# A change to a kernel

A Trainium2 kernel in raw Bass. Each change is traced through the code before it is run; then its result is given, and at the end why.

## The inputs

From the reference program:

~~~python
D_MODEL = 1024
BATCH = 1
SEQ = 1024
DEPTH = 1
DEC_BATCH = 8
DEC_SEQ = 4
PAST_LEN = 512
PAGE_SIZE = 128
H_M = 4
DK_M = 128
DV_M = 128
W_M = H_M * DV_M
H_F = 8
DH_F = 64
W_F = H_F * DH_F
D_FF = -(-8 * D_MODEL // (3 * 256)) * 256
PLE_DIM = 256
CHUNK = 128
Q_BLOCK = 128
EPS = 1e-6
F_SCALE = DH_F ** -0.5
K_SCALE_M = DK_M ** -0.5
SPLIT_SIZES = (W_M, W_M, W_M, W_M, H_M, H_M, W_F, W_F, W_F, H_F, D_MODEL, D_MODEL)
D_IN = sum(SPLIT_SIZES)
kernel_name = 'mlstm_fox_gated_hybrid_step'
_drawn_inputs = setup_inputs
def setup_inputs(seed: int = 0) -> dict:
    key = jax.random.key(seed)
    ks = iter(jax.random.split(key, 48))
    f32 = jnp.float32
    def nrm(shape, scale):
        return jax.random.normal(next(ks), shape, f32) * scale
    n_pages = PAST_LEN // PAGE_SIZE
    n_used = DEC_BATCH * n_pages
    n_pool = n_used + n_used // 4
    page_table = jax.random.permutation(next(ks), n_pool)[:n_used].reshape(DEC_BATCH, n_pages).astype(jnp.int32)
    return {
        'x_prompt': nrm((BATCH, SEQ, D_MODEL), 1.0),
        'x_sample': nrm((DEC_BATCH, DEC_SEQ, D_MODEL), 1.0),
        'p_prompt': nrm((DEPTH, BATCH, SEQ, PLE_DIM), 1.0),
        'p_sample': nrm((DEPTH, DEC_BATCH, DEC_SEQ, PLE_DIM), 1.0),
        'cache_k': nrm((DEPTH, n_pool, PAGE_SIZE, H_F, DH_F), 1.0),
        'cache_v': nrm((DEPTH, n_pool, PAGE_SIZE, H_F, DH_F), 1.0),
        'cache_logf': jax.nn.log_sigmoid(2.5 + nrm((DEPTH, n_pool, PAGE_SIZE, H_F), 1.0)),
        'state_C': nrm((DEPTH, DEC_BATCH, H_M, DK_M, DV_M), 0.1),
        'state_n': nrm((DEPTH, DEC_BATCH, H_M, DK_M), 0.1),
        'state_m': nrm((DEPTH, DEC_BATCH, H_M), 1.0),
        'page_table': page_table,
        'g_mix': 1.0 + nrm((DEPTH, D_MODEL), 0.02),
        'w_in': nrm((DEPTH, D_MODEL, D_IN), D_MODEL ** -0.5),
        'b_mi': nrm((DEPTH, H_M), 0.1),
        'b_mf': jnp.linspace(3.0, 6.0, H_M, dtype=f32)[None, :] + nrm((DEPTH, H_M), 0.1),
        'b_ff': jnp.linspace(1.0, 4.0, H_F, dtype=f32)[None, :] + nrm((DEPTH, H_F), 0.1),
        'g_mh': 1.0 + nrm((DEPTH, H_M, DV_M), 0.02),
        'g_qn': 1.0 + nrm((DEPTH, DH_F), 0.02),
        'g_kn': 1.0 + nrm((DEPTH, DH_F), 0.02),
        'w_pa': nrm((DEPTH, W_M, D_MODEL), W_M ** -0.5),
        'w_pb': nrm((DEPTH, W_F, D_MODEL), W_F ** -0.5),
        'w_out': nrm((DEPTH, D_MODEL, D_MODEL), D_MODEL ** -0.5),
        'g_ffn': 1.0 + nrm((DEPTH, D_MODEL), 0.02),
        'w_gu': nrm((DEPTH, D_MODEL, 2 * D_FF), D_MODEL ** -0.5),
        'w_down': nrm((DEPTH, D_FF, D_MODEL), D_FF ** -0.5),
        'g_ple': 1.0 + nrm((DEPTH, D_MODEL), 0.02),
        'w_ple_gate': nrm((DEPTH, D_MODEL, D_MODEL), D_MODEL ** -0.5),
        'w_ple_proj': nrm((DEPTH, PLE_DIM, D_MODEL), PLE_DIM ** -0.5),
    }
def setup_inputs(seed=0):
    import zlib
    import numpy as np
    out = dict(_drawn_inputs(seed))
    spreads = {}
    factors = {'g_mh': 8.0, 'g_qn': 8.0, 'g_kn': 2.798, 'g_ffn': 4.319, 'g_ple': 8.0}
    for name, (base, spread) in spreads.items():
        noise = np.random.default_rng([zlib.crc32(name.encode()), seed]).standard_normal(out[name].shape)
        drawn = base * np.exp(spread * noise) if base else spread * noise
        out[name] = jnp.asarray(drawn.astype(out[name].dtype))
    for name, factor in factors.items():
        out[name] = (out[name] * factor).astype(out[name].dtype)
    return out
~~~

## The kernel

This version passes the check below. Parts that the changes do not touch are left out, as marked.

~~~python
from contextlib import ExitStack
import concourse.bass as bass
from concourse import mybir
F32 = mybir.dt.float32
F32R = mybir.dt.float32r
BF16 = mybir.dt.bfloat16
I32 = mybir.dt.int32
ALU = mybir.AluOpType
ACT = mybir.ActivationFunctionType
AX = mybir.AxisListType
P = 128
D = 1024
KC = D // P
SEQ = 1024
DB, DS = 8, 4
NS = DB * DS
T = SEQ + NS
NT = 3
TW = T // NT
HT = T // 4
HM, DM = 4, 128
HF, DH = 8, 64
W = 512
NCH = SEQ // P
PAGES, PAGE = 4, 128
# ... lines 26 to 32 left out
OFF_MI, OFF_FQ, OFF_FF, OFF_MO, OFF_GA = 2048, 2056, 3592, 1536, 3600
GW = 96
KB = 1024
def program(nc, a, o):
    ctx = ExitStack()
    with ctx:
        def at(name, kb, shape, dt=F32):
            return nc.alloc_sbuf_tensor_at(name, shape, dt, offset=BASE + kb)
        made = []
        def sem(name):
            made.append(ctx.enter_context(nc.semaphore(name)))
            return made[-1]
        BASE = 16512
        ROOM = 212800
        b01 = [ctx.enter_context(nc.psum_tensor(f"bank{i}", [P, 512], F32)) for i in range(2)]
        PAIR = [ctx.enter_context(nc.psum_tensor(f"pair{i}", [P, 1024], F32)) for i in range(3)]
        BANK = b01 + [PAIR[i][:, j * 512:(j + 1) * 512] for i in range(3) for j in range(2)]
        top = [0]
        def take(name, shape, dt=F32):
            n = 1
            for s in shape[1:]:
                n *= s
            size = (n * (2 if dt == BF16 else 4) + 31) // 32 * 32
            t = at(name, top[0], shape, dt)
            top[0] += size
            return t
        ident = take("ident", [P, P])
        ones = take("ones", [P, P])
        epsc = take("epsc", [P, 1])
# ... lines 62 to 71 left out
        wgl = at("wgl", col_at, [P, KC, GW], F32R)
        gq2 = take("gq2", [P, 2])
        gcol = take("gcol", [P, KC])
        ptb = take("ptb", [1, DB * PAGES], I32)
# ... lines 76 to 78 left out
        acth = take("acth", [P, KC, T], F32R)
        actl = take("actl", [P, KC, T], F32R)
# ... lines 81 to 90 left out
        fwl.append(take("fwl2", [P, KC, P], F32R))
        fout.append(take("fout2", [P, T]))
# ... lines 93 to 100 stand in the diff
        top[0] = phase_base
        gx = take("gx", [GW, T])
# ... lines 103 to 113 left out
        top[0] = attn_base
        wraw = take("wraw", [P, 4, 2, W])
# ... lines 116 to 122 stand in the diff
        top[0] = attn_base
        k_in = take("k_in", [P, NCH + 1, DM])
# ... lines 125 to 139 left out
        dn = at("dn", top[0], [P, SEQ])
# ... lines 141 to 154 left out
        top[0] = attn3_base
# ... lines 156 to 170 left out
        top[0] = max(top[0], attn2_end)
# ... lines 172 to 177 left out
        top[0] = attn3_base
# ... lines 179 to 192 left out
        top[0] = yb_at + PAGES * PAGE * 8
# ... lines 194 to 198 left out
        raw, wha, wla, gs, after = [], [], [], [], []
# ... lines 200 to 211 left out
        top[0] = t_base
# ... lines 213 to 221 left out
        top[0] = attn_consts
# ... lines 223 to 229 left out
        top[0] = acts_base
# ... lines 231 to 249 left out
        top[0] = late
# ... lines 251 to 255 left out
        top[0] = late + 4 * FSZ
# ... lines 257 to 260 left out
        top[0] = attn_consts
# ... lines 262 to 264 left out
        top[0] = ROOM - KC * T * 4
# ... lines 266 to 281 left out
        top[0] = late + 3 * D * 4 + 3 * TW * 4
# ... lines 283 to 287 left out
        top[0] = late + 4 * FSZ
# ... lines 289 to 293 left out
        top[0] = t_base
# ... lines 295 to 298 left out
        top[0] = attn_consts
        rv7 = take("rv7", [P, NT, TW])
        assert top[0] <= attn_consts_end
        def lg_bank(i):
            at = i % 2 * 512 if i < 4 else 0
            return pA[:, at:at + (i + 1) * P]
        def tp_bank(i):
            at = i % 2 * 512 if i < 4 else 0
# ... lines 307 to 322 left out
            def step(self, ins):
                ins.then_inc(self.sem, 1)
                self.k += 1
                self.eng.wait_ge(self.sem, self.base + self.k + (self.g * self.per if self.per else 0))
# ... lines 327 to 331 left out
        consts = sem("consts")
        dve_own = sem("dve_own")
        act_own = sem("act_own")
        pool_own = sem("pool_own")
        pool_own2 = sem("pool_own2")
        x_in = [sem(f"x_in{i}") for i in range(6)]
# ... lines 338 to 343 stand in the diff
        xhi_done = sem("xhi_done")
        xlo_done = sem("xlo_done")
        wg_in = sem("wg_in")
        wg_hi = sem("wg_hi")
        wg_lo = sem("wg_lo")
# ... lines 349 to 356 left out
        w_hi1 = sem("w_hi1")
        w_lo1 = sem("w_lo1")
        unit_mm = sem("unit_mm")
        unit_out = sem("unit_out")
# ... lines 361 to 399 left out
        g_in = sem("g_in")
# ... lines 401 to 417 left out
        pt_in = sem("pt_in")
# ... lines 419 to 526 left out
        y7_done = again("y7_done")
        y7_st = [again(f"y7_st{i}") for i in range(4)]
        spare = again("spare")
# ... lines 530 to 535 stand in the diff
            return o["zA"][q * T:(q + 1) * T, :] if q < 2 else o["v_all"]
        def trows(i):
            return P if i < NCH else NS
        def cut(t):
            return slice(t * TW, (t + 1) * TW)
# ... lines 541 to 556 left out
        def x_form(x, m):
            if x == "t3":
                return t3x[:, 2 * m:2 * m + 2].rearrange("p k (t i) -> p k t i", t=NT)
            first, h = {"b11": (0, 0), "t2": (0, 0), "b12": (0, 1), "t1": (0, 1), "b21": (4, 0), "t4": (4, 0), "b22": (4, 1)}[x]
# ... lines 561 to 589 left out
        def bank_p(n, f, s):
            return BANK[(14 * n + 2 * f + s) % 8][:, 0:HT]
        def bank_first(h, up, s):
            return BANK[(6 + 4 * h + 2 * up + s) % 8][:, 0:HT]
        EVENTS = [("v6", 0), ("v6", 1), ("c11", 0), ("c11", 1), ("v7", 0), ("v7", 1), ("u2", 0), ("w", 0), ("u2", 1), ("w", 1),
                  ("u1", 0), ("u1", 1), ("g2", 0), ("g2", 1)]
        def event(n, what, s):
            return 14 * (n - 1) + EVENTS.index((what, s)) + 1
# ... lines 598 to 608 left out
        @block.sync
        def _(sp):
# ... lines 611 to 619 stand in the diff
            def store_unit(u):
                i = u % XTILES
                rows = trows(i)
# ... lines 623 to 634 stand in the diff
            for u in range(XTILES, 2 * XTILES):
                store_unit(u)
            sp.wait_ge(rows_done, 1)
            RS = o["rows"]
# ... lines 639 to 642 left out
            sp.dma_start(o["m_prompt"][0].rearrange("b h -> h b"), m_row[:, SEQ - 1:SEQ], allow_slow_non_contiguous=True).then_inc(misc_out, 16)
            sp.dma_start(o["m_sample"][0].rearrange("b h -> h b"), m_row[:, SEQ + DS - 1::DS], allow_slow_non_contiguous=True).then_inc(misc_out, 16)
            sp.wait_ge(col_done, 1)
            sp.dma_start(o["logf_prompt"][0, 0].rearrange("(c p) h -> p c h", p=P), col[:, 0:NCH, 64:64 + HF], allow_slow_non_contiguous=True).then_inc(misc_out, 16)
# ... lines 647 to 649 left out
            def load_chunk(n, src):
# ... lines 651 to 654 left out
                sp.dma_start(fraw[j][:], w_v[:, :, src:src + P]).then_inc(fw_in[j], 16)
# ... lines 656 to 660 left out
            for i in range(3):
                sp.wait_ge(unit_st[i], 16 * XTILES)
# ... lines 663 to 710 left out
            def load_qk(g):
                if g:
                    sp.wait_ge(qk_lo, 2 * g)
                rows = slice(g * DH, (g + 1) * DH)
# ... lines 715 to 842 left out
            def store_hidden(n):
                sp.wait_ge(h1_done, 2 * n + 2)
                sp.wait_ge(h2_done, 2 * n + 2)
                rows = o["hf"][n * P:(n + 1) * P, :].rearrange("p (t h i) -> p h t i", t=NT, h=2)
# ... lines 847 to 935 left out
        def _(pool):
            nc.gpsimd.memset(ones[:], 1.0)
            nc.gpsimd.memset(epsc[:], EPS).then_inc(consts, 1)
            nc.gpsimd.memset(wg[:], 0.0)
            nc.gpsimd.memset(gbias[:], 0.0).then_inc(consts, 1)
            def split_group(q, j):
                pool.wait_ge(w_hi1, q * PIECES + j + 1)
                nc.gpsimd.tensor_tensor(wl1[:, q % 2, 2 * j:2 * j + 2, :], wraw[:, j], wh1[:, q % 2, 2 * j:2 * j + 2, :].bitcast(F32),
                                        ALU.subtract).then_inc(w_lo1, 1)
            def split_chunk(n):
# ... lines 946 to 955 stand in the diff
            nc.gpsimd.memset(maskT[:], 0.0).then_inc(pool_own, 1)
            nc.gpsimd.memset(maskS[:], 0.0).then_inc(pool_own, 1)
# ... lines 958 to 965 left out
            nc.gpsimd.affine_select(out=maskS[:], in_=maskS[:], compare_op=ALU.is_ge, fill=NEG, base=0,
                                    pattern=[[1, NS]], channel_multiplier=-1).then_inc(pool_own, 1)
# ... lines 968 to 976 stand in the diff
            begin_phase(pool, 2)
            split_chunk(3)
            split_chunk(4)
            for g in range(HM):
                rB8 = rB[:, 0:SEQ].rearrange("p (c t) -> p c t", t=P)
                pool.wait_ge(rows_in, 48 * g + 48)
                nc.gpsimd.tensor_tensor(rB8, rB8, maskT[:].unsqueeze(1).to_broadcast([P, NCH, P]), ALU.add).then_inc(pool_own, 1)
                pool.wait_ge(pool_own, 6 + g + 1)
                nc.gpsimd.tensor_tensor(rB[0:NS, SEQ:], rB[0:NS, SEQ:], maskS[:], ALU.add)
                pool.wait_ge(gcur_done, g + 1)
                nc.gpsimd.tensor_tensor(rB8, rB8, gcur[:, 0:NCH].unsqueeze(2).to_broadcast([P, NCH, P]), ALU.add).then_inc(rm_done, 1)
# ... lines 988 to 993 left out
            nc.gpsimd.memset(vf[:, :, DH:], 1.0).then_inc(consts, 1)
            def low_q(g, own, value):
                pool.wait_ge(qk_hi, 2 * g + 1)
                pool.wait_ge(own, value)
                nc.gpsimd.tensor_tensor(qst[DH:, g % 2], qd[DH:, :], qst[DH:, g % 2].bitcast(F32), ALU.subtract).then_inc(qk_lo, 1)
                pool.wait_ge(qk_lo, 2 * g + 1)
            def low_k(g):
                pool.wait_ge(qk_hi, 2 * g + 2)
                nc.gpsimd.tensor_tensor(klo[:, g % 2], kd[:], khh[:, g % 2].bitcast(F32), ALU.subtract).then_inc(qk_lo, 1)
# ... lines 1003 to 1009 left out
            pool.wait_ge(pt_in, 16)
# ... lines 1011 to 1082 left out
            def low_weight(n, f):
                pool.wait_ge(wf_hi, weights_before(n) + f + 1)
                nc.gpsimd.tensor_tensor(wfl[:, f].rearrange("p (k n) -> p k n", k=4), weight_form(n, f),
                                        wfh[:, f].rearrange("p (k n) -> p k n", k=4).bitcast(F32), ALU.subtract).then_inc(wf_lo, 1)
            for n in range(1, PAIRS):
# ... lines 1088 to 1095 left out
                nc.gpsimd.tensor_tensor(weight_form(n, 3), a11, a21, ALU.subtract).then_inc(ws_done, 1)
                pool.wait_ge(ws_done, sums + 1)
                nc.gpsimd.tensor_tensor(a21, a21, a22, ALU.add).then_inc(ws_done, 1)
                pool.wait_ge(ws_done, sums + 2)
                nc.gpsimd.tensor_tensor(weight_form(n, 1), a21, a11, ALU.subtract).then_inc(ws_done, 1)
                for f in range(1 if n == 1 else 0, 7):
                    low_weight(n, f)
                    if f == 2:
                        pool.wait_ge(wf_lo, weights_before(n) + 3)
                        nc.gpsimd.tensor_tensor(a12, a12, weight_form(n, 1), ALU.subtract).then_inc(ws_done, 1)
            def add_square7(t, c):
                pool.wait_ge(sqr7, KC * t + c + 1)
                if c == 1:
                    if t == 2:
                        pool.wait_ge(ss7_mm, 1)
                    nc.gpsimd.tensor_tensor(sqs[:, t % 2, :], sqa[:, 0, :], sqa[:, 1, :], ALU.add).then_inc(sq7, 1)
                else:
                    pool.wait_ge(sq7, 7 * t + c - 1)
                    nc.gpsimd.tensor_tensor(sqs[:, t % 2, :], sqs[:, t % 2, :], sqa[:, c % 4, :], ALU.add).then_inc(sq7, 1)
            for n in range(STEPS):
                pool.wait_ge(wd_hi, n + 1)
                nc.gpsimd.tensor_tensor(wdl[n % 3][:], wdr[n % 3][:], wdh[n % 3][:].bitcast(F32), ALU.subtract).then_inc(wd_lo, 1)
                if n >= 8 and n % 4 == 0 and n < 40:
                    j = n // 4 - 2
                    pool.wait_ge(gw_hi, j + 1)
                    nc.gpsimd.tensor_tensor(gwl[:, j], gwr[j % 2][:], gwh[:, j].bitcast(F32), ALU.subtract).then_inc(gw_lo, 1)
                for t, first in ((0, NFF + 3), (1, 2 * NFF + 3)):
                    if first < n < first + KC:
                        add_square7(t, n - first)
            for c in range(1, KC):
                add_square7(2, c)
            end_phase(pool)
        @block.scalar
# ... lines 1129 to 1163 stand in the diff
                act.wait_ge(fw_in[j], 16 * turn)
                before = n - 3 if n < 4 + 3 * HM else n - 2
# ... lines 1166 to 1214 stand in the diff
                    gate_high(u - 20)
            end_phase(act)
            begin_phase(act, 2)
            def gate_out(n, t):
# ... lines 1219 to 1222 left out
                ins = nc.scalar.copy(fout[j][:, cut(t)], BANK[u % 2][:, 0:TW])
                if n >= 4 and (n - 4) % 3 < 2:
                    if t == 0 and n >= 7:
                        act.wait_ge(n2_done, 2 * ((n - 4) // 3 - 1) + j + 1)
                    ins = nc.scalar.activation(sqn[:, j, cut(t)], BANK[u % 2][:, 0:TW], ACT.Square)
# ... lines 1228 to 1232 left out
            def mean_out(g, s):
                act.wait_ge(n2_mm, 6 * g + s + 1)
                nc.scalar.activation(sqn[:, s // 3, cut(s % 3)], pQ[:, 0:TW], ACT.Ln, scale=1.0 / DH, bias=epsc[:]).then_inc(n2_ln, 1)
# ... lines 1236 to 1240 left out
            for g in range(HM):
# ... lines 1242 to 1244 left out
                nc.scalar.activation(nmB[:], nmB[:], ACT.Exp).then_inc(aexp, 1)
# ... lines 1246 to 1250 left out
                nc.scalar.activation(rB[0:NS, SEQ:], rB[0:NS, SEQ:], ACT.Exp, bias=gcur[0:NS, NCH:NCH + 1]).then_inc(e_done, 1)
# ... lines 1252 to 1293 left out
            def high_qk(g, which):
# ... lines 1295 to 1297 left out
                dst, src = ((qst, qd), (khh, kd))[which]
# ... lines 1299 to 1387 left out
            for h in range(HM):
                act.wait_ge(hm_done, h + 1)
                nc.scalar.copy(acth[:, h, :], rvm[:, h, :]).then_inc(hm_hi, 1)
                if h != 1:
                    sigmoid5((5, 0, 6, 7)[h])
            with act.Fori(0, 2) as g:
                for c in range(4):
                    act.wait_ge(g5_in[c % 2], g * 32 + 16 * (c // 2) + 80)
                    nc.scalar.activation(gs[c % 2][:], gs[c % 2][:], ACT.Sigmoid).then_inc(g5_sig, 1)
                    for t in range(NT):
                        act.wait_ge(t_done, g * 12 + 3 * c + t + 1 + 6)
                        act.sem_inc(spare, 1)
                        nc.scalar.copy(th[:, bass.ds(g * 4 + c, 1), t * TW:(t + 1) * TW].rearrange("p a t -> p (a t)"), tmp[:, t, :]).then_inc(t_hi, 1)
            def high_weight(n, f):
# ... lines 1402 to 1410 left out
                nc.scalar.copy(wfh[:, weight_slot(n, f)].rearrange("p (k n) -> p k n", k=4), weight_form(n, f)).then_inc(wf_hi, 1)
            for c in range(KC):
                if c == 1:
                    act.wait_ge(p_in, 16)
                    for k in range(2):
                        nc.scalar.copy(pTh[:, k, :], pin[:, k, :]).then_inc(pt7_hi, 1)
                if c == 2:
                    act.wait_ge(pj_in, 16)
                    for k in range(2):
                        nc.scalar.copy(pjh[:, k, :], pjr[:, k, :]).then_inc(pj_hi, 1)
# ... lines 1421 to 1425 left out
                for t in range(NT):
                    act.wait_ge(x5_done, 3 * c + t + 4)
                    act.wait_ge(sum5, 3 * c + t + 1)
                    nc.scalar.activation(sqt[:, t, :], XR[:, c, cut(t)], ACT.Square).then_inc(sq5, 1)
            for t in range(NT):
                act.wait_ge(ss5_mm, t + 1)
                nc.scalar.activation(rv[t][:], BANK[4 + t][:, 0:TW], ACT.Ln, scale=1.0 / D, bias=epsc[:]).then_inc(act_own, 1)
            for t in range(NT):
                act.wait_ge(act_own, 5 + t + 1)
                nc.scalar.activation(rvB[:, cut(t)], rv[t][:], ACT.Exp, scale=-0.5).then_inc(rv_done, 1)
            def proj_out(u):
                act.wait_ge(pj_mm, u + 1)
                act.wait_ge(pj_st[u % 3], 16 * (u // 3))
                nc.scalar.copy(pjs[:, u % 3, :], bank_proj(u)).then_inc(pj_outa, 1)
            def high_form(x, m):
# ... lines 1441 to 1453 left out
                nc.scalar.copy(split_form(xfh, x, m), x_form(x, m)).then_inc(xf_hi, 1)
# ... lines 1455 to 1481 left out
            def high_down(n):
# ... lines 1483 to 1485 left out
                nc.scalar.copy(wdh[n % 3][:], wdr[n % 3][:]).then_inc(wd_hi, 1)
                act.wait_ge(hb_in[n % 3], 16 * (n // 3 + 1))
                nc.scalar.copy(hbh[n % 3][:], hbr[n % 3][:]).then_inc(hb_hi, 1)
            for n in range(1, PAIRS):
                at_p = products_before(n) + 1
                more = n + 1 < PAIRS
                for s in range(2):
# ... lines 1493 to 1495 left out
                    nc.scalar.copy(s1[:, s], bank_p(n, 0, s)).then_inc(s1_done, 1)
# ... lines 1497 to 1511 left out
            def square7(t, c):
                act.wait_ge(x6_done, KC * t + c + 1)
                x = XR[:, c, cut(t)]
# ... lines 1515 to 1517 left out
                nc.scalar.activation(sqa[:, c % 4, :], x, ACT.Square).then_inc(sqr7, 1)
                nc.scalar.activation(xph[t // 2][:, c, :], x, ACT.Identity, scale=gv[:, HM + KC + c:HM + KC + c + 1]).then_inc(xp_hi, 1)
            def rms7(t):
                act.wait_ge(ss7_mm, t + 1)
                nc.scalar.activation(rv7[:, t], BANK[2 + t // 2][:, 0:TW], ACT.Ln, scale=1.0 / D, bias=epsc[:]).then_inc(act_own, 1)
                act.wait_ge(act_own, 8 + t + 1)
                nc.scalar.activation(rv7[:, t], rv7[:, t], ACT.Exp, scale=-0.5).then_inc(rv7_done, 1)
            def sigmoid7(v):
                act.wait_ge(pgn, v + 1)
                nc.scalar.activation(gn[:, v % 2], gn[:, v % 2], ACT.Sigmoid).then_inc(sg7, 1)
            for n in range(STEPS):
                if n >= 2:
                    high_down(n)
                if n >= 7 and (n - 7) % 4 == 0 and n < 39:
                    j = (n - 7) // 4
                    act.wait_ge(gw_in[j % 2], 16 * (j // 2 + 1))
                    nc.scalar.copy(gwh[:, j], gwr[j % 2][:]).then_inc(gw_hi, 1)
# ... lines 1535 to 1539 left out
                for t, first in ((0, NFF + 3), (1, 2 * NFF + 3)):
                    if first <= n < first + KC:
                        square7(t, n - first)
# ... lines 1543 to 1550 left out
            for v in range(2 * KC, 3 * KC):
                sigmoid7(v)
            end_phase(act)
# ... lines 1554 to 1579 stand in the diff
            own.step(nc.vector.memset(rr[:], 0.0))
            nc.vector.memset(keep[:, 0:SEQ:P], 0.0)
            own.step(nc.vector.memset(keep[:, SEQ::DS], 0.0))
            for t in range(NT):
                ins = nc.vector.tensor_scalar(gx[:, t * TW:(t + 1) * TW], BANK[5 + t][0:GW, 0:TW], gbias[:, 0:1], None, ALU.add)
            ins.then_inc(gate_x, 1)
            dve.wait_ge(gate_l, 1)
            own.step(nc.vector.scalar_tensor_tensor(out=glf[:], in0=gx[:], scalar=0.0, in1=gt[:], op0=ALU.min, op1=ALU.subtract))
            own.step(nc.vector.tensor_copy(mlf[:], glf[32:32 + HM, :]))
            own.step(nc.vector.tensor_tensor_scan(b_row, keep[:], mlf[:], 0.0, ALU.mult, ALU.add))
            own.step(nc.vector.tensor_tensor(rr[0:HM, :], gx[0:HM, :], b_row, ALU.subtract))
            own.step(nc.vector.tensor_copy(lfm[:], mlf[:]))
            own.step(nc.vector.tensor_copy(igm[:], gx[0:HM, :]))
            own.step(nc.vector.tensor_tensor(smt[:], mlf[:, SEQ::DS], sm[:], ALU.add))
            own.step(nc.vector.tensor_tensor(igm[:, SEQ::DS], smt[:], gx[0:HM, SEQ::DS], ALU.max))
            own.step(nc.vector.memset(lfm[:, SEQ::DS], NEG))
            own.step(nc.vector.tensor_tensor_scan(m_row[:], lfm[:], igm[:], 0.0, ALU.add, ALU.max))
            own.step(nc.vector.memset(ms_row[:, 0:P], 0.0))
            own.step(nc.vector.tensor_copy(ms_row[:, P:SEQ].rearrange("h (c t) -> h c t", t=P),
                                           m_row[:, P - 1:SEQ - 1:P].unsqueeze(2).to_broadcast([HM, NCH - 1, P])))
# ... lines 1600 to 1613 left out
            nc.vector.tensor_copy(col[0:NS, 8, :], BANK[4][0:NS, 3 * GW:4 * GW]).then_inc(col_done, 1)
            end_phase(dve)
            begin_phase(dve, 2)
            dve.wait_ge(g_in, 64)
# ... lines 1618 to 1685 left out
            def bias3(g, i):
# ... lines 1687 to 1692 left out
                own.step(nc.vector.tensor_tensor_reduce(out=lg[:, i % 2, 0:(i + 1) * P], in0=lg_bank(i), in1=nF[:, g % 2, 0:(i + 1) * P],
                                               scale=1.0, scalar=-3.0e38, op0=ALU.add, op1=ALU.max,
# ... lines 1695 to 1943 left out
            def residual(t):
                if t == 0:
                    dve.wait_ge(xr2_in, 16 * KC)
                for c in range(KC):
                    dve.wait_ge(dn_mm, KC * t + c + 1)
                    nc.vector.tensor_tensor(XR[:, c, cut(t)], XR[:, c, cut(t)], bank_down(c), ALU.add).then_inc(x6_done, 1)
            def low_ple(t, c):
                dve.wait_ge(xp_hi, KC * t + c + 1)
                nc.vector.scalar_tensor_tensor(out=xpl[t // 2][:, c, :], in0=XR[:, c, cut(t)], scalar=gv[:, HM + KC + c:HM + KC + c + 1],
                                               in1=xph[t // 2][:, c, :].bitcast(F32), op0=ALU.mult, op1=ALU.subtract).then_inc(xp_lo, 1)
            def out7(v):
# ... lines 1955 to 1959 left out
                nc.vector.tensor_tensor(gn[:, v % 2], bank_gate(v), rv7[:, t], ALU.mult).then_inc(pgn, 1)
# ... lines 1961 to 1965 left out
                nc.vector.tensor_tensor(yq[:, v % 4, :], gn[:, v % 2], XR[:, c, cut(t)], ALU.add).then_inc(y7_done, 1)
            for n in range(STEPS):
# ... lines 1968 to 1974 left out
                for t, first in ((0, NFF + 4), (1, 2 * NFF + 4)):
                    if first <= n < first + KC:
                        low_ple(t, n - first)
# ... lines 1978 to 1984 left out
                out7(v)
            end_phase(dve)
# ... lines 1987 to 2025 stand in the diff
                        for k in range(KC):
                            for w, x in ((wgh, acth), (wgh, actl), (wgl, acth)):
                                ins = nc.tensor.matmul(BANK[5 + t][0:GW, 0:TW], w[:, k, :], x[:, k, cut(t)],
# ... lines 2029 to 2031 left out
                unit(u)
            pe.wait_ge(consts, 3)
            for u in range(2 * XTILES, 3 * XTILES):
                if u == 2 * XTILES + 2:
                    pe.wait_ge(rows_done, 1)
                    for i in range(XTILES):
                        bank, c = (3, i) if i < 5 else (4, i - 5)
                        rows = trows(i)
                        ins = nc.tensor.transpose(BANK[bank][0:rows, c * GW:(c + 1) * GW], rr[:, i * P:i * P + rows], ident[0:GW, 0:GW])
                    ins.then_inc(col_mm, 1)
                unit(u)
            end_phase(pe)
            def gate_unit(n, t, quarter=None):
                j, u = slot_of(n) if n < 4 + 3 * HM else n % 2, 3 * n + t
                if quarter in (None, 0):
                    if t == 0:
                        pe.wait_ge(f_lo, n + 1)
                    if u < 2:
                        pe.wait_ge(unit_out, 3 * XTILES)
# ... lines 2051 to 2059 left out
            def mean_unit(g, s):
# ... lines 2061 to 2065 left out
                nc.tensor.matmul(pQ[:, 0:TW], blk[:], sqn[:, s // 3, cut(s % 3)], start=True, stop=True).then_inc(n2_mm, 1)
# ... lines 2067 to 2132 left out
            def logits3(g, i):
# ... lines 2134 to 2141 left out
                for c in range(0, n, 512):
                    w = min(512, n - c)
                    last = c + w == n
# ... lines 2145 to 2222 left out
            def values4(g):
# ... lines 2224 to 2227 left out
                for i in range(PAGES):
                    for b in range(GB):
                        rows = slice(b * NS, (b + 1) * NS)
# ... lines 2231 to 2436 left out
ROWS = ("rows", (3 * HM + HF, T))
def kernel(**inputs):
# ... lines 2439 to 2442 left out
    arrays, ins, outs = {}, {}, {}
# ... lines 2444 to 2454 left out
        ins[name] = nc.dram_tensor(f"in_{name}", x.shape, mybir.dt.from_np(x.dtype), kind="ExternalInput").ap()
    for name, shape in OUTS:
        outs[name] = nc.dram_tensor(f"out_{name}", shape, F32, kind="ExternalOutput").ap()
    for name, shape in SCRATCH:
        outs[name] = nc.dram_tensor(f"scratch_{name}", shape, F32, kind="Internal").ap()
    outs["rows"] = nc.dram_tensor("scratch_rows", ROWS[1], F32, kind="Internal").ap()
# ... lines 2461 to 2467 left out
~~~

## The check

Each version is built for the chip and then run in the instruction-level simulator with its race detector on. The run must end, and the outputs must be finite and agree with the reference within bounds. A version can fail by a data race, a semaphore race, a deadlock, NaN or inf, wrong values, a read of memory that it has not written, or a refusal by the build. The simulator fills memory that was never written with NaN and refuses most reads of bytes that still belong to an earlier tile. The race detector takes semaphore waits and drains, with what follows from them, as order. Queue order serves between TensorE's matmuls and transposes, except in the row-tile case below; on another engine it does not order a compute instruction's write after an earlier compute instruction's read, whatever the distance. It also counts as data races, when nothing orders them, two engines on one PSUM bank and 32-partition quadrant, reads included; two matmuls from different row tiles of one tiling mode into one bank and quadrant; and two Pool instructions in which different Q7 cores both read or both write the same 16 partitions, the cores being counted from each operand's start partition. A wait on an engine's compute instruction covers its earlier compute instructions. Most reads of SBUF or PSUM bytes last written under another tensor's name are refused, padding included.

## Change 1, to the kernel above

~~~diff
--- before.py
+++ after.py
@@ -93,8 +93,8 @@
         attn_base = top[0]
         top[0] = phase_base
         xr = take("xr", [P, KC, T])
-        sq0 = take("sq0", [P, 4, TW])
-        xn = take("xn", [P, 2, TW])
+        sq0 = take("sq0", [P, 4, 3 * P])
+        xn = take("xn", [P, 2, 3 * P])
         wg = take("wg", [P, KC, GW])
         wgh = take("wgh", [P, KC, GW], F32R)
         assert top[0] <= attn_base, top[0]
@@ -116,7 +116,10 @@
         wh1 = take("wh1", [P, 2, KC, W], F32R)
         wl1 = take("wl1", [P, 2, KC, W], F32R)
         stage = take("stage", [P, 3, W])
+        sq1 = at("sq1", top[0] - (3 * W + 8 * W) * 4, [P, 8, 3 * P])
+        sq2 = at("sq2", top[0] - (3 * W + 16 * W + 8 * W) * 4, [P, 4, 3 * P])
         gbias = take("gbias", [GW, 1])
+        rcol = take("rcol", [P, 3, 8])
         sm = take("sm", [HM, DB])
         smt = take("smt", [HM, DB])
         assert top[0] <= ROOM, top[0]
@@ -338,6 +341,10 @@
         gcol_in = sem("gcol_in")
         small_in = sem("small_in")
         sq_done = sem("sq_done")
+        sq_add = sem("sq_add")
+        uhi_done = sem("uhi_done")
+        ulo_done = sem("ulo_done")
+        rcol_done = sem("rcol_done")
         ssum_mm = sem("ssum_mm")
         r_done = sem("r_done")
         xn_done = sem("xn_done")
@@ -530,6 +537,15 @@
         XTILES = NCH + 1
         PIECES = 4
         GROUPS = 3
+        NORMED = [(1, k) for k in range(KC)] + [(0, k) for k in range(5)] + [(2, k) for k in range(KC)] + [(0, k) for k in range(5, KC)]
+        def normed_by(t, k):
+            return NORMED.index((t, k)) + 1
+        def cut3(t):
+            return slice(t * 3 * P, min((t + 1) * 3 * P, T))
+        def width3(t):
+            return min(3 * P, T - t * 3 * P)
+        def square_parts(t):
+            return ((sq1[:, 0:4], sq1[:, 4:8]), (sq0[:], sq2[:]), (sq0[:], sq1[:, 0:4]))[t]
         GCOLS = (512, 1024, OFF_FQ + 1024)
         FOX_Q, FOX_K, M_Q = 24, 0, 20
         def plane(q):
@@ -611,9 +627,9 @@
             w_v = a["w_in"][0].rearrange("(k p) n -> p k n", p=P)
             xT_v = a["xT"].rearrange("(k p) t -> p k t", p=P)
             def load_x(t, h):
-                sp.dma_start(xr[:, 4 * h:4 * h + 4, cut(t)], xT_v[:, 4 * h:4 * h + 4, cut(t)]).then_inc(x_in[2 * t + h], 16)
-            def load_group(q):
-                for j in range(PIECES):
+                sp.dma_start(xr[:, 4 * h:4 * h + 4, cut3(t)], xT_v[:, 4 * h:4 * h + 4, cut3(t)]).then_inc(x_in[2 * t + h], 16)
+            def load_group(q, first=0, last=PIECES):
+                for j in range(first, last):
                     if q:
                         sp.wait_ge(w_lo1, (q - 1) * PIECES + j + 1)
                     sp.dma_start(wraw[:, j], w_v[:, 2 * j:2 * j + 2, GCOLS[q]:GCOLS[q] + W]).then_inc(w_in1[j], 16)
@@ -623,12 +639,23 @@
                 sp.wait_ge(unit_out, u + 1)
                 sp.dma_start(plane(u // XTILES)[i * P:i * P + rows, :], stage[0:rows, u % 3]).then_inc(unit_st[u % 3], 16)
             load_x(0, 0)
+            load_group(0, 0, 1)
             load_x(0, 1)
-            load_group(0)
+            load_group(0, 1)
             for t in range(1, NT):
                 load_x(t, 0)
                 load_x(t, 1)
             load_group(1)
+            sp.wait_ge(consts, 2)
+            for c, n, src in ((0, HM, OFF_MI), (32, HM, OFF_MI + HM), (64, HF, OFF_FF)):
+                sp.dma_start(wg[:, :, c:c + n], w_v[:, :, src:src + n], allow_slow_non_contiguous=True).then_inc(wg_in, 16)
+            for lo, n, name in ((0, HM, "b_mi"), (32, HM, "b_mf"), (64, HF, "b_ff")):
+                sp.dma_start(gbias[lo:lo + n, :], a[name].rearrange("a h -> h a"), allow_slow_non_contiguous=True).then_inc(small_in, 16)
+            sp.dma_start(sm[:], a["state_m"][0].rearrange("b h -> h b"), allow_slow_non_contiguous=True).then_inc(small_in, 16)
+            sp.dma_start(ptb[:], a["page_table"].rearrange("b n -> (b n)").unsqueeze(0)).then_inc(pt_in, 16)
+            for half in range(2):
+                for j, name in enumerate(("g_qn", "g_kn")):
+                    sp.dma_start(gq2[half * DH:(half + 1) * DH, j:j + 1], a[name].rearrange("a d -> d a"), allow_slow_non_contiguous=True).then_inc(g_in, 16)
             for u in range(XTILES):
                 store_unit(u)
             load_group(2)
@@ -946,10 +973,6 @@
                 j = slot_of(n) if n < 4 + 3 * HM else n % 2
                 pool.wait_ge(f_hi, n + 1)
                 nc.gpsimd.tensor_tensor(fwl[j][:], fraw[j][:], fwh[j][:].bitcast(F32), ALU.subtract).then_inc(f_lo, 1)
-            for j in range(PIECES):
-                split_group(0, j)
-            pool.wait_ge(wg_hi, 1)
-            nc.gpsimd.tensor_tensor(wgl[:], wg[:], wgh[:].bitcast(F32), ALU.subtract).then_inc(wg_lo, 1)
             nc.gpsimd.memset(ident[:], 0.0).then_inc(pool_own, 1)
             nc.gpsimd.memset(identb[:], 0.0).then_inc(pool_own, 1)
             nc.gpsimd.memset(maskb[:], 0.0).then_inc(pool_own, 1)
@@ -968,9 +991,13 @@
             pool.wait_ge(pool_own, 6)
             nc.gpsimd.affine_select(out=maskS[:], in_=maskS[:], compare_op=ALU.is_ge, fill=NEG, base=0,
                                     pattern=[[-DS, DB], [0, DS]], channel_multiplier=1).then_inc(consts, 1)
-            for q in range(1, GROUPS):
-                for j in range(PIECES):
-                    split_group(q, j)
+            pool.wait_ge(ssum_mm, 3)
+            for j in range(PIECES):
+                split_group(1, j)
+            pool.wait_ge(wg_hi, 1)
+            nc.gpsimd.tensor_tensor(wgl[:], wg[:], wgh[:].bitcast(F32), ALU.subtract).then_inc(wg_lo, 1)
+            for j in range(PIECES):
+                split_group(2, j)
             for n in range(3):
                 split_chunk(n)
             end_phase(pool)
@@ -1129,35 +1156,44 @@
         def _(act):
             w_v = a["w_in"][0].rearrange("(k p) n -> p k n", p=P)
             act.dma_start(gcol[:], a["g_mix"][0].rearrange("(k p) -> p k", p=P), allow_slow_non_contiguous=True).then_inc(gcol_in, 16)
-            act.wait_ge(consts, 2)
-            for c, n, src in ((0, HM, OFF_MI), (32, HM, OFF_MI + HM), (64, HF, OFF_FF)):
-                act.dma_start(wg[:, :, c:c + n], w_v[:, :, src:src + n], allow_slow_non_contiguous=True).then_inc(wg_in, 16)
             def split_group(q, j):
                 act.wait_ge(w_in1[j], 16 * q + 16)
                 if q == 2:
                     act.wait_ge(unit_mm, XTILES)
                 nc.scalar.copy(wh1[:, q % 2, 2 * j:2 * j + 2, :], wraw[:, j]).then_inc(w_hi1, 1)
+            def unnormed_high(k):
+                act.wait_ge(x_in[k // 4], 16)
+                nc.scalar.activation(acth[:, k, cut3(0)], xr[:, k, cut3(0)], ACT.Identity, scale=gcol[:, k:k + 1]).then_inc(uhi_done, 1)
             def squares(t):
-                for k in range(KC):
-                    act.wait_ge(x_in[2 * t + k // 4], 16)
-                    if t or k >= 4:
-                        act.wait_ge(ssum_mm, KC * t + k - 3)
-                    nc.scalar.activation(sq0[:, k % 4, :], xr[:, k, cut(t)], ACT.Square).then_inc(sq_done, 1)
-            def rms(t):
-                r = BANK[3 + t][:, 0:TW]
-                act.wait_ge(ssum_mm, KC * t + KC)
+                for h, part in enumerate(square_parts(t)):
+                    act.wait_ge(x_in[2 * t + h], 16)
+                    if t == 2:
+                        act.wait_ge(ssum_mm, 2)
+                    nc.scalar.activation(part[:, :, 0:width3(t)], xr[:, 4 * h:4 * h + 4, cut3(t)], ACT.Square).then_inc(sq_done, 1)
+            def rms_log(t):
+                r = BANK[3 + t][:, 0:width3(t)]
+                act.wait_ge(ssum_mm, t + 1)
                 nc.scalar.activation(r, r, ACT.Ln, scale=1.0 / D, bias=epsc[:]).then_inc(act_own, 1)
-                act.wait_ge(act_own, t + 1)
+            def rms_exp(t):
+                r = BANK[3 + t][:, 0:width3(t)]
+                act.wait_ge(act_own, t + 2 if t else 1)
                 nc.scalar.activation(r, r, ACT.Exp, scale=-0.5).then_inc(r_done, 1)
-            def high_part(t, k):
-                act.wait_ge(xn_done, KC * t + k + 1)
-                nc.scalar.copy(acth[:, k, cut(t)], xn[:, k % 2, :]).then_inc(xhi_done, 1)
+            def high_part(i):
+                t, k = NORMED[i]
+                act.wait_ge(xn_done, i + 1)
+                if t == 0:
+                    act.wait_ge(unit_mm, 3)
+                nc.scalar.copy(acth[:, k, cut3(t)], xn[:, i % 2, 0:width3(t)]).then_inc(xhi_done, 1)
             def unit_evac(u):
                 rows = trows(u % XTILES)
                 act.wait_ge(unit_mm, u + 1)
                 if u >= 3:
                     act.wait_ge(unit_st[u % 3], 16 * (u // 3))
-                nc.scalar.copy(stage[0:rows, u % 3], BANK[u % 3][0:rows, :]).then_inc(unit_out, 1)
+                if u < 3:
+                    act.wait_ge(rcol_done, 1)
+                    nc.scalar.activation(stage[0:rows, u % 3], BANK[u % 3][0:rows, :], ACT.Identity, scale=rcol[:, u, 0:1]).then_inc(unit_out, 1)
+                else:
+                    nc.scalar.copy(stage[0:rows, u % 3], BANK[u % 3][0:rows, :]).then_inc(unit_out, 1)
             def gate_high(n):
                 j = slot_of(n) if n < 4 + 3 * HM else n % 2
                 turn = n // 3 + 1 if j == 2 else (n + 2) // 3 if n < 4 + 3 * HM else 5 + (n - 4 - 3 * HM) // 2 + 1
@@ -1166,49 +1202,57 @@
                 if before >= 0:
                     act.wait_ge(f_mm, 3 * before + 3)
                 nc.scalar.copy(fwh[j][:], fraw[j][:]).then_inc(f_hi, 1)
+            act.wait_ge(gcol_in, 16)
+            for k in range(4):
+                unnormed_high(k)
+            split_group(0, 0)
+            for j in range(1, 3):
+                unnormed_high(2 * j + 2)
+                unnormed_high(2 * j + 3)
+                split_group(0, j)
+            split_group(0, 3)
             squares(0)
-            rms(0)
-            for k in range(KC):
-                if k % 2 == 0:
-                    split_group(0, k // 2)
-                high_part(0, k)
             squares(1)
-            unit_evac(0)
-            rms(1)
-            for k in range(KC):
-                high_part(1, k)
-                if k == 3:
-                    unit_evac(1)
+            rms_log(0)
+            columns_of_r = BANK[3][:, 3 * P:3 * P + 24].rearrange("p (i n) -> p i n", n=8)
+            nc.scalar.activation(rcol[:], columns_of_r, ACT.Ln, scale=1.0 / D, bias=epsc[:]).then_inc(act_own, 1)
+            rms_log(1)
+            rms_exp(0)
+            rms_exp(1)
+            act.wait_ge(act_own, 2)
+            nc.scalar.activation(rcol[:], rcol[:], ACT.Exp, scale=-0.5).then_inc(rcol_done, 1)
+            for i in range(KC):
+                high_part(i)
+                if 3 <= i < 6:
+                    unit_evac(i - 3)
             squares(2)
-            unit_evac(2)
-            rms(2)
-            for k in range(KC):
-                high_part(2, k)
-                if k == 3:
-                    unit_evac(3)
+            for j in range(2):
+                split_group(1, j)
+            for i in range(KC, KC + 5):
+                high_part(i)
+            rms_log(2)
+            rms_exp(2)
+            for i in range(KC + 5, 3 * KC):
+                high_part(i)
+                if 16 <= i < 19:
+                    unit_evac(i - 13)
+                if i in (19, 20):
+                    split_group(1, i - 17)
             act.wait_ge(wg_in, 48)
             nc.scalar.copy(wgh[:], wg[:]).then_inc(wg_hi, 1)
-            for j, (lo, n, name) in enumerate(((0, HM, "b_mi"), (32, HM, "b_mf"), (64, HF, "b_ff"))):
-                act.dma_start(gbias[lo:lo + n, :], a[name].rearrange("a h -> h a"), allow_slow_non_contiguous=True).then_inc(small_in, 16)
-            act.dma_start(sm[:], a["state_m"][0].rearrange("b h -> h b"), allow_slow_non_contiguous=True).then_inc(small_in, 16)
-            act.dma_start(ptb[:], a["page_table"].rearrange("b n -> (b n)").unsqueeze(0)).then_inc(pt_in, 16)
-            for half in range(2):
-                for j, name in enumerate(("g_qn", "g_kn")):
-                    act.dma_start(gq2[half * DH:(half + 1) * DH, j:j + 1], a[name].rearrange("a d -> d a"), allow_slow_non_contiguous=True).then_inc(g_in, 16)
-            for u in range(4, 9):
-                if u < 8:
-                    split_group(1, u - 4)
+            for u in range(6, 9):
                 unit_evac(u)
+            unit_evac(9)
             act.wait_ge(gate_x, 1)
             nc.scalar.activation(gt[:], gx[:], ACT.Abs).then_inc(act_own, 1)
-            act.wait_ge(act_own, 4)
+            act.wait_ge(act_own, 5)
             nc.scalar.activation(gt[:], gt[:], ACT.Exp, scale=-1.0).then_inc(act_own, 1)
-            act.wait_ge(act_own, 5)
+            act.wait_ge(act_own, 6)
             nc.scalar.activation(gt[:], gt[:], ACT.Ln, bias=1.0).then_inc(gate_l, 1)
-            for u in range(9, 18):
+            for u in range(10, 18):
                 unit_evac(u)
-                if u < 13:
-                    split_group(2, u - 9)
+                if u < 14:
+                    split_group(2, u - 10)
             for u in range(18, 27):
                 unit_evac(u)
                 if 20 <= u < 23:
@@ -1554,26 +1598,51 @@
         @block.vector
         def _(dve):
             own = Chain(dve, dve_own)
-            def scaled(t, k):
-                if k == 0:
-                    dve.wait_ge(r_done, t + 1)
-                if KC * t + k >= 2:
-                    dve.wait_ge(xlo_done, KC * t + k - 1)
-                nc.vector.scalar_tensor_tensor(out=xn[:, k % 2, :], in0=xr[:, k, cut(t)], scalar=gcol[:, k:k + 1], in1=BANK[3 + t][:, 0:TW],
-                                               op0=ALU.mult, op1=ALU.mult).then_inc(xn_done, 1)
-            def low_part(t, k):
-                dve.wait_ge(xhi_done, KC * t + k + 1)
-                nc.vector.tensor_tensor(actl[:, k, cut(t)], xn[:, k % 2, :], acth[:, k, cut(t)].bitcast(F32), ALU.subtract).then_inc(xlo_done, 1)
+            def unnormed_low(k):
+                dve.wait_ge(uhi_done, k + 1)
+                nc.vector.scalar_tensor_tensor(out=actl[:, k, cut3(0)], in0=xr[:, k, cut3(0)], scalar=gcol[:, k:k + 1],
+                                               in1=acth[:, k, cut3(0)].bitcast(F32), op0=ALU.mult, op1=ALU.subtract).then_inc(ulo_done, 1)
+            def low_group0(j):
+                dve.wait_ge(w_hi1, j + 1)
+                nc.vector.tensor_tensor(wl1[:, 0, 2 * j:2 * j + 2, :], wraw[:, j], wh1[:, 0, 2 * j:2 * j + 2, :].bitcast(F32),
+                                        ALU.subtract).then_inc(w_lo1, 1)
+            def add_squares1(t):
+                for h, part in enumerate(square_parts(t)):
+                    dve.wait_ge(sq_done, 2 * t + h + 1)
+                    n = width3(t)
+                    own.step(nc.vector.tensor_tensor(part[:, 0:2, 0:n], part[:, 0:2, 0:n], part[:, 2:4, 0:n], ALU.add))
+                    nc.vector.tensor_tensor(part[:, 0, 0:n], part[:, 0, 0:n], part[:, 1, 0:n], ALU.add).then_inc(sq_add, 1)
+            def scaled(i):
+                t, k = NORMED[i]
+                dve.wait_ge(r_done, t + 1)
+                if i >= 2:
+                    dve.wait_ge(xlo_done, i - 1)
+                nc.vector.scalar_tensor_tensor(out=xn[:, i % 2, 0:width3(t)], in0=xr[:, k, cut3(t)], scalar=gcol[:, k:k + 1],
+                                               in1=BANK[3 + t][:, 0:width3(t)], op0=ALU.mult, op1=ALU.mult).then_inc(xn_done, 1)
+            def low_part(i):
+                t, k = NORMED[i]
+                dve.wait_ge(xhi_done, i + 1)
+                nc.vector.tensor_tensor(actl[:, k, cut3(t)], xn[:, i % 2, 0:width3(t)], acth[:, k, cut3(t)].bitcast(F32), ALU.subtract).then_inc(xlo_done, 1)
+            def norm_range(first, last):
+                scaled(first)
+                for i in range(first + 1, last):
+                    scaled(i)
+                    low_part(i - 1)
+                low_part(last - 1)
             own.step(nc.vector.memset(blk[:], 0.0))
             for j in range(2):
                 nc.vector.memset(blk[j * DH:(j + 1) * DH, j * DH:(j + 1) * DH], 1.0)
             dve.wait_ge(gcol_in, 16)
-            for t in range(NT):
-                scaled(t, 0)
-                for k in range(1, KC):
-                    scaled(t, k)
-                    low_part(t, k - 1)
-                low_part(t, KC - 1)
+            for j in range(PIECES):
+                unnormed_low(2 * j)
+                unnormed_low(2 * j + 1)
+                low_group0(j)
+            add_squares1(0)
+            add_squares1(1)
+            norm_range(0, KC)
+            add_squares1(2)
+            norm_range(KC, KC + 5)
+            norm_range(KC + 5, 3 * KC)
             dve.wait_ge(small_in, 64)
             dve.wait_ge(gate_mm, 1)
             nc.vector.memset(keep[:], 1.0)
@@ -1987,39 +2056,58 @@
         @block.tensor
         def _(pe):
             pe.wait_ge(consts, 1)
-            def sum0(t, k):
-                pe.wait_ge(sq_done, KC * t + k + 1)
-                nc.tensor.matmul(BANK[3 + t][:, 0:TW], ones[:], sq0[:, k % 4, :], start=k == 0, stop=k == KC - 1).then_inc(ssum_mm, 1)
-            def unit(u, squares=0):
+            def sums1(t):
+                n = width3(t)
+                parts = square_parts(t)
+                for h, part in enumerate(parts):
+                    pe.wait_ge(sq_add, 2 * t + h + 1)
+                    ins = nc.tensor.matmul(BANK[3 + t][:, 0:n], ones[:], part[:, 0, 0:n], start=h == 0, stop=h == 1)
+                if t == 0:
+                    for i in range(3):
+                        for h, part in enumerate(parts):
+                            ins = nc.tensor.matmul(BANK[3][:, 3 * P + 8 * i:3 * P + 8 * i + 8], part[:, 0, i * P:(i + 1) * P], ones[:, 0:8],
+                                                   start=h == 0, stop=h == 1)
+                ins.then_inc(ssum_mm, 1)
+            def three_units(first):
+                for k in range(KC):
+                    if first == 0 and k in (4, 6):
+                        sums1(k // 2 - 2)
+                    if first == 3 and k == 5:
+                        sums1(2)
+                    if first:
+                        pe.wait_ge(xlo_done, normed_by(first // 3, k))
+                    else:
+                        if k % 2 == 0:
+                            pe.wait_ge(w_lo1, k // 2 + 1)
+                        pe.wait_ge(ulo_done, k + 1)
+                    for u in range(first, first + 3):
+                        rows = trows(u)
+                        if k == 0 and u >= 3:
+                            pe.wait_ge(unit_out, u - 2)
+                        for x, w in ((acth, wh1), (acth, wl1), (actl, wh1)):
+                            ins = nc.tensor.matmul(BANK[u % 3][0:rows, :], x[:, k, u * P:u * P + rows], w[:, 0, k, :],
+                                                   start=k == 0 and (x, w) == (acth, wh1), stop=k == KC - 1 and x is actl)
+                        if k == KC - 1:
+                            ins.then_inc(unit_mm, 1)
+            def unit(u):
                 q, i = u // XTILES, u % XTILES
                 rows = trows(i)
-                third = min(((i + 1) * P - 1) // TW, NT - 1)
-                fresh = q == 0 and (i == 0 or third > (i * P - 1) // TW)
-                if q and i == 0:
+                if i == 0:
                     pe.wait_ge(w_lo1, (q + 1) * PIECES)
-                if u >= 3:
-                    pe.wait_ge(unit_out, u - 2)
+                pe.wait_ge(unit_out, u - 2)
                 n = 0
                 for k in range(KC):
-                    if squares:
-                        sum0(squares, k)
-                    if fresh:
-                        pe.wait_ge(xlo_done, KC * third + k + 1)
-                    if u == 0 and k % 2 == 0:
-                        pe.wait_ge(w_lo1, k // 2 + 1)
+                    if u == XTILES:
+                        pe.wait_ge(xlo_done, max(normed_by(0, k), normed_by(2, KC - 1)))
                     for x, w in ((acth, wh1), (acth, wl1), (actl, wh1)):
                         ins = nc.tensor.matmul(BANK[u % 3][0:rows, :], x[:, k, i * P:i * P + rows], w[:, q % 2, k, :],
                                                start=n == 0, stop=n == 3 * KC - 1)
                         n += 1
                 ins.then_inc(unit_mm, 1)
-            for k in range(KC):
-                sum0(0, k)
-            unit(0)
-            unit(1, squares=1)
-            unit(2)
-            unit(3, squares=2)
-            for u in range(4, 2 * XTILES):
-                if u == 9:
+            for first in range(0, XTILES, 3):
+                three_units(first)
+            for u in range(XTILES, 2 * XTILES):
+                if u == XTILES + 1:
                     pe.wait_ge(wg_lo, 1)
                     for t in range(NT):
                         n = 0
~~~

### Trace

1. Inventory, in diff order.
- `sq0`/`xn` widen to 384 columns.
- `sq1`, `sq2` are placed over `wl1`/`wh1`; `rcol` is new.
- New semaphores are `sq_add`, `uhi_done`, `ulo_done`, `rcol_done`.
- `NORMED`, `cut3`, `width3`, `square_parts` are new index helpers.
- SP: loads use `cut3`, the first group loads are interleaved, and the small DMAs move here from ACT.
- Pool: group 0 split is removed, groups 1 and 2 move behind `ssum_mm` 3.
- ACT: unnormed high parts, merged squares, `rms_log`/`rms_exp`, an `rcol` Ln and Exp, evacuation with scale; `act_own` waits become 5 and 6 at the gate.
- DVE: unnormed low parts, group 0 low parts, square additions, norms in `NORMED` order.
- PE: `sums1`, `three_units`, reworked `unit`; the gate starts at unit 10.

2. Where do the overlays lie? After `stage`, top minus 11W*4 is the start of `stage` minus 8W*4. `wl1` is 2*8*512*4 = 32768 bytes, so `sq1` starts at `wl1[:,1]` and uses 12288 of 16384 bytes. `sq2` starts 16384 bytes before `wl1`, at `wh1[:,1]`, and uses 6144. Group 0 uses only slot 0. The Pool write of `wl1[:,1]` follows `pool.wait_ge(ssum_mm, 3)`, after all sums. ACT writes `wh1[:,1]` after `squares(2)`, whose wait for `ssum_mm` 2 covers the last read of `sq2`. Later reads of these slots follow writes under their own names. The space total cannot be formed; growth is 512+256+96 bytes.

3. Do tokens match? Three units cover 384 rows: units 0-2 are t=0, 3-5 are t=1, 6-8 are t=2 with 288 columns (128+128+32). `NORMED` gives t=1 at i 0-7, t=0 k 0-4 at 8-12, t=2 at 13-20, t=0 k 5-7 at 21-23. `normed_by(1,k)` is k+1, `normed_by(2,k)` is 14+k. Unit 9 waits for 21 and, at k=7, for 24, so normalized t=0 data is complete.

4. Is the unnormed data overwritten early? `high_part` for t=0 waits `unit_mm` 3 before writing `acth`, and the `actl` write waits `xhi_done` after it. The deferred scale is per token: `part[:,0,i*P:(i+1)*P]` as stationary with `ones[:,0:8]` gives [128,8], the row sum per token. Each new start clears only written bits in BANK[3], and the earlier groups there are complete, so their data stays. Columns 384 to 407 fit the bank.

5. Squares: for t=0, two ACT writes raise `sq_done` to 2; DVE folds four chunks into two, waits through `own.step`, folds into one, raises `sq_add`. For t=2, `sq0` and `sq1[:,0:4]` are rewritten only after `ssum_mm` 2, covering PE's reads and, through `sq_add`, DVE's accesses. Banks 3, 4, 5 change hands through `ssum_mm` and `r_done`. The gate writes BANK[5] after unit 9 has waited `xlo_done` 24, so DVE is done with it.

6. Can the shared increments of `w_lo1` race? DVE supplies 1-4. Pool's 5 follows `ssum_mm` 3, which PE posts inside `three_units(3)`, after PE waited `w_lo1` 4. The two sources are ordered.

7. Deadlock, by hand. PE at k=4 needs `sq_add` 2; ACT reaches `squares(0)` after eight high parts and four splits, with no PE dependence. `unit_evac(0)` at i=3 needs units 0-2, which need only sums 0 and 1. PE at first=3, k=5 needs `sq_add` 6, which DVE gives after norm items 0-7; ACT feeds these and then `squares(2)`. `rms_log(2)` follows items 8-12, whose wait is `unit_mm` 3. Units 6-8 need `unit_out` 4-6, evacuated at i 16-18. SP's `load_group(1)` needs only DVE's four. No cycle is visible.

8. Moved DMAs: SP waits `consts` 2, after the memsets of `wg` and `gbias`. ACT lost that wait, but its first use of `epsc` follows `ssum_mm`, and PE had waited `consts` 1. The totals for `small_in`, `wg_in`, `g_in` and `pt_in` are unchanged.

9. Count of `act_own`. Before: three Ln in `rms` gave 1-3, gate Abs gave 4, Exp gave 5. After: log(0) 1, `rcol` Ln 2, log(1) 3, log(2) 4, Abs 5, Exp 6. Local waits agree: exp(0) waits 1, exp(1) waits 3, `rcol` Exp waits 2, exp(2) waits 4, the gate waits 5 and 6. Does anything later use an absolute value?

10. Yes. Unchanged code does three `nc.scalar.activation(rv[t][:], ..., ACT.Ln, ...).then_inc(act_own, 1)`, then `act.wait_ge(act_own, 5 + t + 1)` before `activation(rvB[:, cut(t)], rv[t][:], ACT.Exp, ...)`. Base 5 is exactly the old phase-1 total, and `rms7` with `8 + t + 1` continues it, so the printed counts indicate that the semaphore is not reset between. Its base is now 6: the three Ln raise it to 7, 8, 9, while the waits ask for 6, 7, 8. At t=0 the value is 6 before any of these Ln finishes, so the Exp of `rv[0]` is not held for its producer. At t=2 the wait for 8 covers the Ln of `rv[1]`, not of `rv[2]`.

11. Does queue order save it? The check orders by semaphores and drains, with queue order serving only TensorE. The Trainium skill's VectorE page reports stale same-engine reads without a semaphore, including a ScalarE accumulator output used by the next op. The printed lines put no other wait between Ln(2) and its Exp. `rms7(t)` has the same slip: Ln gives 10 first, but its wait asks for 9, already met, with the in-place Exp immediately behind.

12. Other own-semaphores: `pool_own` counts are unchanged. The six new `own.step` calls count themselves within their `Chain`; any later base for `dve_own` is in omitted lines.

13. Weighing: the new early phase is consistently ordered. The extra `act_own` increment leaves the later absolute waits one short, so unordered write and read of `rv[t]` should be reported as a data race, before any comparison of values. The residual doubt is an unseen reset or adjustment.

Verdict before the run: it fails with a data race (chance of passing: 6 in 100).

### Result

The version failed with a data race.

~~~text
RaceCondition: Single-core race (core 0)
READ(rv0_182) without proper synchronization with prior op WRITE(rv0_182) which is Activation instruction #600, but this READ is only synchronized with Activation instructions through #599.
Prior Instruction I-5072 : ACT Activation wait:S[w_in1_1]>=1 out=[dt.float32@rv0_182_set:[[352, 128], [1, 352]]] in=[dt.float32@pair1_set:[[1024, 128], [1, 352]], dt.float32@epsc_51_set:[[1, 128], [1, 1]], 0.0009765625, 0] func=ActivationFunctionType.Ln  update:S[act_own]++1
Current Instruction I-5078 : ACT Activation wait:S[act_own]>=6 out=[dt.float32@rvB_185_set:[[1056, 128], [1, 352]]] in=[dt.float32@rv0_182_set:[[352, 128], [1, 352]], 0, -0.5, 0] func=ActivationFunctionType.Exp  update:S[w_lo1]++1
~~~

## Trying a fix

Step 10 found this fault: I-5078 waits `act_own` for 6, while I-5072, the Ln of `rv0`, is instruction #600 and only #599 is covered. The increment of the extra `rcol` Ln, if it is kept, puts the bases at 6 and, for the same slip in `rms7`, 9.

~~~diff
--- before.py
+++ after.py
@@ -1476,5 +1476,5 @@
                 nc.scalar.activation(rv[t][:], BANK[4 + t][:, 0:TW], ACT.Ln, scale=1.0 / D, bias=epsc[:]).then_inc(act_own, 1)
             for t in range(NT):
-                act.wait_ge(act_own, 5 + t + 1)
+                act.wait_ge(act_own, 6 + t + 1)
                 nc.scalar.activation(rvB[:, cut(t)], rv[t][:], ACT.Exp, scale=-0.5).then_inc(rv_done, 1)
             def proj_out(u):
@@ -1565,5 +1565,5 @@
                 act.wait_ge(ss7_mm, t + 1)
                 nc.scalar.activation(rv7[:, t], BANK[2 + t // 2][:, 0:TW], ACT.Ln, scale=1.0 / D, bias=epsc[:]).then_inc(act_own, 1)
-                act.wait_ge(act_own, 8 + t + 1)
+                act.wait_ge(act_own, 9 + t + 1)
                 nc.scalar.activation(rv7[:, t], rv7[:, t], ACT.Exp, scale=-0.5).then_inc(rv7_done, 1)
             def sigmoid7(v):
~~~

The gate ends at 6, so the three Ln of `rv` give 7 to 9 and those of `rv7` 10 to 12, exactly the counts the patched waits ask for. No increment or space total changes, and a deadlock would need a reset that the message does not suggest. The remaining risk is a later wait on `act_own` in left-out lines, or a second fault hidden behind this one; both look small. Chance of passing: 88 in 100.

The patched version passed the check.

The run confirms that both shifted bases pass the check; the patched version was not run on a chip. The patch cures the fault: the Exps on `rv` and `rv7` now wait for their own Ln. It gives up no part of the change. The `rms7` hunk was not tested alone, so its need rests on the count. Moving the `rcol` Ln to a semaphore of its own, with the shifted early waits put back, should by the count also serve; that was not run.

## Why change 1 failed

The deciding rule is the check's: on ScalarE a semaphore wait or a drain, not queue order, orders a read after a write. Before the change, the bases 5 and 8 matched the increments posted earlier, so each Exp waited for its own Ln.

Chip harm is unclear. The Trainium skill's page on VectorE perf modes calls a same-engine read-after-write unsafe without a semaphore, but measures other pairs and says one intervening DVE op removes it. Here two Ln stand between the Ln of `rv[0]` and its Exp, while in `rms7` Ln and Exp are adjacent; not run.

The trace in hindsight. The forecast was right, by the right cause. Steps 9 and 10 decided it: the recount of `act_own`, then the later absolute waits held against it. Step 10 inferred from printed counts that no reset intervenes; the message and the patched version agree with that. Step 11's second slip, in `rms7`, follows from the same count and is mended in the patched version, though no run tested it alone. Step 12 left later bases of `dve_own` to omitted lines; the patched version changes none and passed.

To carry over. When a change adds or removes an increment of a semaphore that later code waits on with absolute constants, recount the running total through every later wait on it, including those in phases the diff does not touch.
